# A change to a kernel

A Trainium2 kernel in raw Bass. Each change is traced through the code before it is run; then its result is given, and at the end why.

## The inputs

From the reference program:

~~~python
D_MODEL = 1024
BATCH = 1
SEQ = 512
DEPTH = 1
GLA_HEADS = 4
GLA_DK = D_MODEL // 2 // GLA_HEADS
GLA_DV = D_MODEL // GLA_HEADS
GLA_QK_W = GLA_HEADS * GLA_DK
GLA_V_W = GLA_HEADS * GLA_DV
GLA_GATE_RANK = 16
GLA_GATE_NORMALIZER = 16.0
GLA_LOG_GATE_MIN = -0.5
GLA_CHUNK = 64
SWA_HEADS = 8
SWA_KV_HEADS = 2
SWA_HEAD_DIM = 128
SWA_Q_W = SWA_HEADS * SWA_HEAD_DIM
SWA_KV_W = SWA_KV_HEADS * SWA_HEAD_DIM
SWA_WINDOW = 128
SWA_BLOCK = 128
ROPE_THETA = 10000.0
D_FF = -(-8 * D_MODEL // (3 * 256)) * 256
NORM_EPS = 1e-6
IN_SPLITS = (GLA_QK_W, GLA_QK_W, GLA_V_W, GLA_V_W, GLA_GATE_RANK, GLA_GATE_RANK,
             SWA_Q_W, SWA_KV_W, SWA_KV_W, D_MODEL, D_MODEL)
D_IN = sum(IN_SPLITS)
MEM_LEN = 256
DA_HEADS = 8
DA_HEAD_DIM = 64
DA_QK = DA_HEADS * 2 * DA_HEAD_DIM
DA_V = DA_HEADS * 2 * DA_HEAD_DIM
Q_BLOCK = 128
SSD_EXPAND = 2
SSD_INNER = SSD_EXPAND * D_MODEL
SSD_HEAD_DIM = 64
SSD_HEADS = SSD_INNER // SSD_HEAD_DIM
SSD_GROUPS = 4
SSD_STATE = 128
def setup_inputs(seed=0):
    out = dict(first_inputs(seed))
    for name, value in second_inputs(seed + 1).items():
        if name != "x":
            out[name + "_2"] = value
    return out
def setup_inputs(seed=0):
    import zlib
    import numpy as np
    out = dict(_drawn_inputs(seed))
    spreads = {}
    factors = {'gla_gate_bias_fwd': 8.0,
     'gla_gate_bias_bwd': 8.0,
     'gla_out_norm_g': 5.75,
     'swa_q_norm_g': 8.0,
     'swa_k_norm_g': 8.0,
     'swa_sinks': 8.0,
     'norm_ffn_g': 2.925,
     'ffn1_pre_g_2': 4.055,
     'ffn1_post_g_2': 5.74,
     'mix_pre_g_2': 2.84,
     'mix_post_g_2': 4.493,
     'b_gate_2': 8.0,
     'da_lambda_q1_2': 4.701,
     'da_lambda_k1_2': 8.0,
     'da_subln_g_2': 20.886,
     'ssd_conv_b_2': 4.117,
     'ssd_norm_g_2': 15.7,
     'xa_pre_g_2': 5.467,
     'xa_post_g_2': 25.931,
     'mem_norm_g_2': 3.531,
     'ffn2_pre_g_2': 40.06,
     'ffn2_post_g_2': 200.0,
     'ssd_D_2': 8.0}
    for name, (base, spread) in spreads.items():
        noise = np.random.default_rng([zlib.crc32(name.encode()), seed]).standard_normal(out[name].shape)
        drawn = base * np.exp(spread * noise) if base else spread * noise
        out[name] = __import__('jax').numpy.asarray(drawn.astype(out[name].dtype))
    for name, factor in factors.items():
        out[name] = (out[name] * factor).astype(out[name].dtype)
    return out
~~~

## The kernel

This version passes the check below. Parts that the changes do not touch are left out, as marked.

~~~python
from collections import namedtuple
from contextlib import ExitStack
import numpy as np
import concourse.bass as bass
from concourse import mybir
F32 = mybir.dt.float32
F32R = mybir.dt.float32r
ACT = mybir.ActivationFunctionType
ALU = mybir.AluOpType
AX = mybir.AxisListType.X
P = 128
S = 512
# ... lines 13 to 24 left out
SSD_GROUPS, SSD_HEADS, SSD_P, SSD_STATE = 4, 32, 64, 128
# ... lines 26 to 48 left out
def alloc(nc, ctx, c):
# ... lines 50 to 65 left out
    c.hi_done = ctx.enter_context(nc.semaphore("w_hi_done"))
    c.lo_done = ctx.enter_context(nc.semaphore("w_lo_done"))
# ... lines 68 to 90 left out
def stream_loads(c, sp, stream, following, after=None):
# ... lines 92 to 181 left out
    sem = lambda name: held.enter_context(c.nc.semaphore(tag + name))
# ... lines 183 to 196 left out
        sb, ps, sem = local(c, ctx)
# ... lines 198 to 239 left out
        sem, sb = local(c, ctx)[2], local(c, room)[0]
# ... lines 241 to 284 left out
        sb, ps, sem = local(c, ctx)
# ... lines 286 to 308 left out
        sb, ps, sem = local(c, ctx)
# ... lines 310 to 327 left out
def trunk_programs(c, ctx, room, merged, merged_done, streams, following, gains, parts, y, root_x, banks, lam, dead):
# ... lines 329 to 336 left out
    sem, sb = local(c, ctx)[2], local(c, room)[0]
# ... lines 338 to 507 left out
    def vector(dve):
        def pair(i, n, units, gain):
            for t in range(2):
# ... lines 511 to 517 left out
                dve.sem_inc(root.x_done, 1)
                split_lo(c, dve, i, last)
                root.split_lo(dve, 2 * i + t, KC * n, gain)
        def gate_up(i, f):
# ... lines 522 to 525 left out
            dve.sem_inc(c.acc_free[0], 1)
# ... lines 527 to 581 left out
def front_programs(c, ctx, phase, inputs, gate_inputs, y_hi, y_lo):
    sb, ps, sem = local(c, ctx)
# ... lines 584 to 607 left out
    low_done, lr_done, z_done, clamped, softplus, gated, cum_done = (
# ... lines 609 to 612 left out
    kv_done, states, out_done, squared, total, rstd_done, y_done, y_hi_done, y_lo_done, chain, log_done = (
# ... lines 614 to 620 left out
    def y_split_hi(act, i):
        for e in range(2):
            act.wait_ge(y_done, 2 * i + e + 1)
# ... lines 624 to 651 left out
    def tensor(pe):
# ... lines 653 to 679 left out
        def gate_z(i):
# ... lines 681 to 685 left out
            for d in range(2):
                pe.matmul(b[(0 if i == 0 else 2) + d][:], ups[32 * d:32 * d + 16, i * P:(i + 1) * P], lr[32 * d:32 * d + 16, :],
                          start=True, stop=True).then_inc(z_done, 1)
        def score(i):
            pe.wait_ge(ready, 6 * (i + 1))
            if i > 0:
                pe.wait_ge(y_done, 2 * i)
# ... lines 693 to 784 left out
    def scalar(act):
# ... lines 786 to 837 left out
        def output_gate(i, e):
            wait_tile(c, act, 0, 6 * i + 4 + e)
            if e == 0:
                act.wait_ge(y_done, 2 * i)
            act.activation(gate[:, e, :], c.acc[e][:], ACT.Silu).then_inc(c.acc_free[e], 1)
            wait_evacuated(c, act, 0, 6 * i + 4 + e)
            act.sem_inc(gate_done, 1)
# ... lines 845 to 917 left out
    def vector(dve):
# ... lines 919 to 949 left out
        def rooted(to, k, scale=1.0):
            wait_tile(c, dve, 0, k)
            return dve.scalar_tensor_tensor(to, c.acc[k % 2][:], scale, rstd0[:], ALU.mult, ALU.mult).then_inc(c.acc_free[k % 2], 1)
        def clamp(i):
            if i >= 2:
                dve.wait_ge(exps, 4 * (i - 1))
            for d, bias in enumerate(("gla_gate_bias_fwd", "gla_gate_bias_bwd")):
                dve.wait_ge(z_done, 2 * i + d + 1)
# ... lines 958 to 1006 left out
        def normed_output(i):
            dve.wait_ge(rstd_done, i + 1)
            dve.wait_ge(gate_done, 2 * i + 2)
            for e in range(2):
                chained(dve.scalar_tensor_tensor(y[:, e, :], b[e][:], vec(c, "gla_out_norm_g", e), rstd[:],
                                                 ALU.mult, ALU.mult))
                dve.tensor_tensor(y[:, e, :], y[:, e, :], gate[:, e, :], ALU.mult).then_inc(y_done, 1)
# ... lines 1014 to 1016 left out
        for bank in range(2):
            dve.sem_inc(c.acc_free[bank], 1)
# ... lines 1019 to 1065 left out
        dve.sem_inc(gate_raw, 1)
# ... lines 1067 to 1074 left out
        dve.sem_inc(gate_raw, 1)
# ... lines 1076 to 1104 left out
class Attention:
    def __init__(self, c, ctx, keys, maps, dv, scale, bias, turns=2, places=None, banks=None):
        sb, ps, sem = local(c, ctx)
# ... lines 1108 to 1129 left out
    def start_pe(self, pe):
        pe.sem_inc(self.turned, 2 * NT)
        pe.sem_inc(self.outs, self.dv)
    def start_dve(self, dve):
        dve.sem_inc(self.read, 2)
        dve.sem_inc(self.y_free, self.dv)
    def start_act(self, act):
        act.sem_inc(self.pt_done, self.turns)
# ... lines 1138 to 1149 left out
    def maxima(self, dve, g, par, floor=3e38):
        dve.wait_ge(self.turned, (g + 1) * NT)
        for n in range(NT):
            count = self.keys[n][1] * P
            for m in range(self.maps):
                j = n * self.maps + m
                dve.wait_ge(self.scored, g * self.n + j + 1)
                dve.sem_inc(self.seen, 1)
# ... lines 1158 to 1196 left out
class GatedTiles:
    def __init__(self, c, ctx, y, out):
        sb, ps, sem = local(c, ctx)
# ... lines 1200 to 1212 left out
    def argument(self, dve, i, u, g):
# ... lines 1214 to 1218 left out
        dve.sem_inc(self.args, 1)
# ... lines 1220 to 1230 left out
def swa_programs(c, ctx, phase, y_hi, y_lo, tables, y_gla, part, linear):
    sb, ps, sem = local(c, ctx)
# ... lines 1233 to 1254 left out
        for to, src in zip((bias, cos, sin), tables):
# ... lines 1256 to 1310 left out
    def scalar(act):
# ... lines 1312 to 1314 left out
        act.sem_inc(mixed_free, 1)
# ... lines 1316 to 1446 left out
def mix_programs(c, ctx, phase, y, attended, before, out_hi, out_lo):
    sb, ps, sem = local(c, ctx)
    last_head, finish_hi, finish_lo, y_done = attended
# ... lines 1450 to 1454 left out
    def tensor(pe):
        enter(c, phase)
        multiply_tile(c, pe, 0, 0, 0, [(c.h_hi, c.h_lo)], between=last_head(pe, SWA_KV - 1))
        multiply_tile(c, pe, 0, 1, 1, [y], norm=Ready(y_done, 1))
# ... lines 1459 to 1498 left out
GH = SSD_HEADS // SSD_GROUPS
# ... lines 1500 to 1503 left out
        sb, ps, sem = local(c, ctx)
# ... lines 1505 to 1516 left out
        for to, src in zip((self.keep, self.last), self.sources):
# ... lines 1518 to 1563 left out
        to = (self.x, self.e)[n]
# ... lines 1565 to 1602 left out
def branch_programs(c, ctx, stream, following, places, y_hi, y_lo, causal, gain, part, steps, root_x, banks, lam, first_units, x_root):
    phase = (stream, following, c.unit, c.tile)
    c.unit, c.tile = c.unit + stream.n, c.tile + stream.tiles
    sb, ps, sem = local(c, ctx)
# ... lines 1607 to 1617 left out
    v_turned, squared, total, rstd_done, y_done, hi_done, lo_done, chain, scaled, v_done = (
# ... lines 1619 to 1726 left out
    def scalar(act):
        enter(c, phase)
        def take_v_tok(g):
# ... lines 1730 to 1732 left out
            act.sem_inc(v_done, 1)
# ... lines 1734 to 1741 left out
        def y_split(g):
            act.wait_ge(y_done, g + 1)
# ... lines 1744 to 1798 left out
    def vector(dve):
# ... lines 1800 to 1834 left out
        def normed_output(g):
# ... lines 1836 to 1841 left out
            dve.sem_inc(y_done, 1)
# ... lines 1843 to 1853 left out
        for g in range(H):
# ... lines 1855 to 1877 left out
            if g == STEPS_BEHIND:
                for n in range(2):
# ... lines 1880 to 1883 left out
                    dve.sem_inc(steps.halved, 1)
# ... lines 1885 to 1906 left out
        dve.wait_ge(gated, KC)
    return Programs(sync, tensor, scalar, vector, gpsimd)
def middle_block(c, ctx, front, swa, mix, merged, merged_done, streams, s_branch, following, gains, parts, part, places, causal, steps):
    sb, ps, sem = local(c, ctx)
    root_x = sb("root_x", [P, S])
    banks = [ps(f"bank{n}") for n in range(6)]
    lam = LambdaTerms(c, ctx, banks[5])
    sb("before_y", [P, LINE])
    dead, c.dead = c.dead, range(c.dead.stop, lam.products.num)
    with ExitStack() as room:
        trunk, first_units, x_root = trunk_programs(c, ctx, room, merged, merged_done, streams, s_branch, gains, parts, part, root_x, banks, lam, dead)
    y_hi, y_lo = (sb(name, [P, KC, S], F32R) for name in ("y_da_hi", "y_da_lo"))
    branch = branch_programs(c, ctx, s_branch, following, places, y_hi, y_lo, causal, gains[3], part, steps, root_x, banks,
                             lam, first_units, x_root)
    c.dead = range(c.dead.start, sem("end").num)
    end = c.unit, c.tile
    block = ctx.enter_context(c.nc.Block())
    @block.sync
    def _(sp):
        front.sync(sp)
        swa.sync(sp)
        mix.sync(sp)
        trunk.sync(sp)
        branch.sync(sp)
    @block.tensor
    def _(pe):
        front.tensor(pe)
        swa.tensor(pe)
        mix.tensor(pe)
        trunk.tensor(pe)
        branch.tensor(pe)
    @block.scalar
    def _(act):
        front.scalar(act)
        swa.scalar(act)
        mix.scalar(act)
        trunk.scalar(act)
        branch.scalar(act)
    @block.vector
    def _(dve):
        front.vector(dve)
        swa.vector(dve)
        mix.vector(dve)
        trunk.vector(dve)
        branch.vector(dve)
    @block.gpsimd
    def _(pool):
        trunk.gpsimd(pool)
    c.unit, c.tile = end
def scan_units(a):
    order = [(n, g) for g in range(SSD_GROUPS) for n in ("b", "c", *(f"{n}{j}" for j in range(GH // 2) for n in "xz"))]
    index = {"b": 0, "c": 1, **{f"x{j}": 2 + j for j in range(4)}, **{f"z{j}": 6 + j for j in range(4)}}
    units = [(KC, lambda i, n=n, g=g: a["w_ssd"][g, index[n]]) for n, g in order]
    units += [(KC, lambda i, g=g: a["w_ssd_out"][g, 0]) for g in range(KC)]
    return units, {u: k for k, u in enumerate(order + [("gate", g) for g in range(KC)])}
EARLY = 6
HID = 110976
EARLY_AT = 209536
PLACES = {"y_ssd_lo": HID + 2560, "y_ssd_early": EARLY_AT, "heads_hi": HID, "heads_lo": HID + 16384, "keys": HID + 32768, "v_tok": HID + 40960, "v": HID + 49152,
          "q": HID + 53248, "s0": HID + 61440, "s1": HID + 65536, "mem_h_hi": HID + 69632, "mem_h_lo": HID + 77824,
          "pt": HID + 86016}
@programs
def scan_programs(c, ctx, phase, places, tok, scratch, part, y_out, gates, y_split):
    sb, ps, sem = local(c, ctx)
    GP, G = GH // 2, SSD_GROUPS
    u, conv = sb("conv_in", [P, 2, LINE + S]), sb("conv", [P, 2, S])
    xs, zs = sb("xs", [P, 2, S]), sb("z_silu", [P, 2, S])
    b_, c_, b_tok = sb("b", [P, S]), sb("c", [P, S]), sb("b_tok", [P, NT, P])
    cb, decay, m = sb("cb", [P, NT, P]), sb("decay", [P, 2, S]), sb("m", [P, 2, S])
    xdt, xend, state = sb("x_dt", [P, NT, P]), sb("x_to_end", [P, 3, P]), sb("state", [P, 3, P])
    moved, pair_decay, sq, rstd = sb("moved", [P, S]), sb("pair_decay", [P, S]), sb("sq", [P, S]), sb("rstd", [P, S])
    mask = sb("mask", [P, P])
    rows, pair_rows = sb("rows", [P, 2, 2, S]), sb("pair_rows", [P, 2, S])
    y_low, early = y_split
    early_hi, early_lo = sem("early_hi"), sem("early_lo")
    px, pst, pb, pn, pd, po = (ps(n) for n in ("px", "pst", "pb", "pn", "pd", "po"))
    mask_in, padded, rows_in = sem("mask_in"), sem("padded"), [sem("rows0"), sem("rows1")]
    taken, convolved, chain, silued, z_done = sem("taken"), sem("conv"), sem("chain"), sem("silu"), sem("z_silu")
    b_turned, b_tok_done, cb_raw, cb_done = sem("b_turned"), sem("b_tok"), sem("cb_raw"), sem("cb")
    turned, x_dt, x_end, state_raw, states = sem("x_turned"), sem("x_dt"), sem("x_end"), sem("state_raw"), sem("states")
# ... lines 1987 to 1992 stand in the diff
    CONV = ["b", "c"] + [f"x{j}" for j in range(GP)]
    small = lambda name, n: c.small[:, SMALL[name][0] + n:SMALL[name][0] + n + 1]
    by_head = lambda ap: ap.rearrange("p t (h d) -> p t h d", h=2)
    rate = lambda i, j, kind, n: tok[:, i, kind, 0:n, 2 * j:2 * j + 2].unsqueeze(3).to_broadcast([P, n, 2, SSD_P])
    def sync(sp):
        enter(c, phase)
        def load_rows(p):
            s, (i, j) = p % 2, divmod(p, GP)
            sp.dma_start(rows[:, s], scratch[i, j].unsqueeze(0).to_broadcast([P, 2, S])).then_inc(rows_in[s], 16)
            for h in range(2):
                sp.dma_start(pair_rows[64 * h:64 * h + 64, s, :],
                             scratch[i, j, h].unsqueeze(0).to_broadcast([64, S])).then_inc(rows_in[s], 16)
        behind = {places[f"x{j + 1}", i] if j + 1 < GP else places["b", i + 1]: GP * i + j
                  for i in range(G) for j in range(GP) if GP * i + j + 2 < GP * G}
        n = c.stream.n
        for k in range(n):
            ahead, unit = (c.stream, k + 2) if k + 2 < n else (c.following, k + 2 - n)
            chunks, src = ahead.units[unit]
            load_unit(c, sp, k % 2, chunks, src(0), 2 * (c.unit + k) + 1, c.stream.units[k][0])
            if k == 1:
                sp.dma_start(mask[:], c.fwd_mask).then_inc(mask_in, 16)
                load_rows(0)
                load_rows(1)
            if k in behind:
                sp.wait_ge(pair_decayed, behind[k] + 1)
                load_rows(behind[k] + 2)
    def tensor(pe):
        enter(c, phase)
        def unit(name, i, between=None):
            k = places[name, i]
            multiply_tile(c, pe, 0, k, k, [(c.h_hi, c.h_lo)], between=between)
        def turn_b(i):
            pe.wait_ge(silued, 6 * i + 1)
            if i > 0:
                pe.wait_ge(cb_done, i)
            for t in range(NT):
                mm = pe.transpose(pb[:, at(t)], b_[:, at(t)], c.ident[:])
            mm.then_inc(b_turned, 1)
        def c_by_b(i):
            pe.wait_ge(silued, 6 * i + 2)
            pe.wait_ge(b_tok_done, i + 1)
            for t in range(NT):
                mm = pe.matmul(pb[:, at(t)], b_[:, at(t)], c_[:, at(t)], start=True, stop=True)
            mm.then_inc(cb_raw, 1)
        def turn_x(p):
            i, j = divmod(p, GP)
            pe.wait_ge(silued, 6 * i + 3 + j)
            if p > 0:
                pe.wait_ge(x_dt, p)
            for t in range(NT):
                mm = pe.transpose(px[:, at(t)], xs[:, j % 2, at(t)], c.ident[:])
            mm.then_inc(turned, 1)
        def make_states(p):
            pe.wait_ge(x_end, p + 1)
            if p > 0:
                pe.wait_ge(states, 5 * p)
            for t in range(3):
                mm = pe.matmul(pst[:, at(t)], b_tok[:, t, :], xend[:, t, :], start=True, stop=True)
            mm.then_inc(state_raw, 1)
        def outputs(p):
            pe.wait_ge(states, 5 * (p + 1))
            if p > 0:
                pe.wait_ge(moved_done, p)
                pe.wait_ge(skip_done, p)
            for t in range(1, NT):
                mm = pe.matmul(po[:, at(t)], state[:, t - 1, :], c_[:, at(t)], start=True, stop=True)
            mm.then_inc(off_done, 1)
            pe.wait_ge(weighed, p + 1)
            for t in range(NT):
                for h in range(2):
                    mm = pe.matmul(pd[64 * h:64 * h + 64, at(t)], xdt[:, t, SSD_P * h:SSD_P * (h + 1)],
                                   m[:, h, at(t)], start=True, stop=True)
            mm.then_inc(diag_done, 1)
        def mean_square(i):
            pe.wait_ge(summed, GP * (i + 1))
            if i > 0:
                pe.wait_ge(rstd_done, i)
            pe.matmul(pn[:], c.ones[:], squares[:], start=True, stop=True).then_inc(total, 1)
        def between(behind):
            def steps(chunk):
# ... lines 2073 to 2075 left out
        for i in range(G):
            p = GP * i
# ... lines 2078 to 2088 left out
            for j in range(2, GP):
                unit(f"x{j}", i, between({0: [(turn_x, p + j - 1)], 6: [(make_states, p + j - 1)]}))
                unit(f"z{j}", i, between({5: [(outputs, p + j - 1)]}))
        p = GP * G
# ... lines 2093 to 2095 left out
        unit("gate", 3, between({5: [(mean_square, G - 1)]}))
        for g in range(4, KC):
            unit("gate", g)
    def scalar(act):
# ... lines 2100 to 2109 left out
        def silu(name, i):
# ... lines 2111 to 2114 left out
            if n == 1 and i > 0:
                act.wait_ge(off_done, GP * i)
            if n >= 2 and GP * i + n - 2 >= 2:
                act.wait_ge(skip_done, GP * i + n - 3)
            to = (b_[:], c_[:])[n] if n < 2 else xs[:, n % 2, :]
            act.activation(to, conv[:, n % 2, :], ACT.Silu).then_inc(silued, 1)
        def z_silu(j, i):
            k, p = places[f"z{j}", i], GP * i + j
            wait_tile(c, act, 0, k)
            if p >= 2:
                act.wait_ge(y_done, p - 1)
            act.activation(zs[:, j % 2, :], c.acc[k % 2][:], ACT.Silu).then_inc(c.acc_free[k % 2], 1)
            wait_evacuated(c, act, 0, k)
            act.sem_inc(z_done, 1)
            split_hi(c, act, 0, k)
        def decays(p):
            i, j = divmod(p, GP)
# ... lines 2132 to 2139 left out
            if p > 0:
                act.wait_ge(moved_done, p)
            act.activation(pair_decay[:], pair_rows[:, p % 2, :], ACT.Exp).then_inc(pair_decayed, 1)
        def square(p):
            i, j = divmod(p, GP)
            act.wait_ge(y_done, p + 1)
            act.wait_ge(summed, p)
            if j == 0:
                if i > 0:
                    act.wait_ge(total, i)
                act.activation(squares[:], y_out[:, p, :], ACT.Square).then_inc(summed, 1)
            else:
                act.activation(sq[:], y_out[:, p, :], ACT.Square).then_inc(squared, 1)
        def root(i):
            act.wait_ge(total, i + 1)
            if i > 0:
                act.wait_ge(y_out_done, GP * i)
# ... lines 2157 to 2169 left out
        for i in range(G):
# ... lines 2171 to 2177 left out
            for j in range(GP):
# ... lines 2179 to 2182 left out
                if j == 0 and i > 0:
                    square(GP * i - 1)
                z_silu(j, i)
                act.preload_act_table_set(EXP_LN_SET)
                decays(GP * i + j)
                if j > 0:
                    square(GP * i + j - 1)
# ... lines 2190 to 2194 left out
        square(GP * G - 1)
        gate(2)
        act.preload_act_table_set(EXP_LN_SET)
        root(G - 1)
        act.preload_act_table(ACT.Sigmoid)
        for g in range(3, KC):
            gate(g)
            if g < KC - 1:
                for p in (2 * g - 6, 2 * g - 5):
                    if p < EARLY:
                        act.activation(early[:, p, :], y_out[:, p, :], ACT.Copy).then_inc(early_hi, 1)
    def vector(dve):
        enter(c, phase)
        n_ = [0]
        def convolve(name, i):
            n = CONV.index(name)
            dve.wait_ge(taken, 6 * i + n + 1)
            wait_evacuated(c, dve, 0, places[name, i])
            for k in (2, 1, 0):
                ins = dve.scalar_tensor_tensor(conv[:, n % 2, :], u[:, n % 2, k:k + S], small("ssd_conv_w_2", 24 * i + 6 * k + n),
                                               conv[:, n % 2, :], ALU.mult, ALU.add)
                if k:
                    n_[0] += 1
                    ins.then_inc(chain, 1)
                    dve.wait_ge(chain, n_[0])
                else:
                    ins.then_inc(convolved, 1)
        def low(name, i):
            split_lo(c, dve, 0, places[name, i])
        def mask_cb(i):
            dve.wait_ge(cb_raw, i + 1)
            dve.tensor_tensor(cb[:], pb[:].rearrange("p (t l) -> p t l", t=NT),
                              mask[:].unsqueeze(1).to_broadcast([P, NT, P]), ALU.mult).then_inc(cb_done, 1)
        def cut(p):
            i, j = divmod(p, GP)
            dve.wait_ge(rows_in[p % 2], 48 * (p // 2 + 1))
            for h in range(2):
                by_chunk = rows[:, p % 2, h].rearrange("p (t l) -> p t l", t=NT)
                ins = dve.tensor_tensor(by_chunk, by_chunk, tok[:, i, SUM, :, 2 * j + h:2 * j + h + 1].to_broadcast([P, NT, P]), ALU.min)
            ins.then_inc(cut_done, 1)
        def weigh(p):
            dve.wait_ge(decayed, p + 1)
            if p % GP == 0:
                dve.wait_ge(cb_done, p // GP + 1)
            if p > 0:
                dve.wait_ge(diag_done, p)
            dve.tensor_tensor(m[:], decay[:], cb[:].rearrange("p t l -> p (t l)").unsqueeze(1).to_broadcast([P, 2, S]),
                              ALU.mult).then_inc(weighed, 1)
        def scale_x(p):
            i, j = divmod(p, GP)
            dve.wait_ge(turned, p + 1)
            if p > 0:
                dve.wait_ge(diag_done, p)
            dve.tensor_tensor(by_head(xdt[:]), by_head(px[:].rearrange("p (t l) -> p t l", t=NT)), rate(i, j, DT, NT),
                              ALU.mult).then_inc(x_dt, 1)
            dve.wait_ge(x_dt, p + 1)
            if p > 0:
                dve.wait_ge(state_raw, p)
            dve.tensor_tensor(by_head(xend[:]), by_head(xdt[:, 0:3]), rate(i, j, TO_END, 3), ALU.mult).then_inc(x_end, 1)
        def make_states(p):
            i, j = divmod(p, GP)
            dve.wait_ge(state_raw, p + 1)
            if p > 0:
                dve.wait_ge(off_done, p)
            dve.tensor_copy(state[:, 0, :], pst[:, at(0)]).then_inc(states, 1)
            for t in (1, 2):
                dve.wait_ge(states, 5 * p + (1 if t == 1 else 3))
                for h in range(2):
                    cols, r = slice(SSD_P * h, SSD_P * (h + 1)), 2 * j + h
                    dve.scalar_tensor_tensor(state[:, t, cols], state[:, t - 1, cols], tok[:, i, WHOLE, t, r:r + 1],
                                             pst[:, t * P + SSD_P * h:t * P + SSD_P * (h + 1)],
                                             ALU.mult, ALU.add).then_inc(states, 1)
        def finish(p):
            i, j = divmod(p, GP)
            dve.wait_ge(off_done, p + 1)
            dve.wait_ge(pair_decayed, p + 1)
            if p > 0:
                dve.wait_ge(joined, p)
            dve.tensor_tensor(moved[:, P:], po[:, P:], pair_decay[:, P:], ALU.mult).then_inc(moved_done, 1)
            dve.wait_ge(diag_done, p + 1)
# ... lines 2275 to 2280 stand in the diff
                dve.wait_ge(squared, (GP - 1) * i + j)
                dve.wait_ge(summed, p)
                dve.tensor_tensor(squares[:], squares[:], sq[:], ALU.add).then_inc(summed, 1)
        def normed_output(i):
            dve.wait_ge(rstd_done, i + 1)
            for p in range(GP * i, GP * (i + 1)):
                dve.scalar_tensor_tensor(y_out[:, p, :], y_out[:, p, :], small("ssd_norm_g_2", p), rstd[:],
                                         ALU.mult, ALU.mult).then_inc(y_out_done, 1)
        dve.memset(u[:, :, 0:3], 0.0).then_inc(padded, 1)
        dve.wait_ge(c.used, c.unit)
        dve.tensor_tensor(part[:, KC - 1, :], part[:, KC - 1, :], c.acc[1][:], ALU.mult).then_inc(c.acc_free[1], 1)
        for h, cols in unit_halves(KC):
            dve.wait_ge(c.hi_done, 2 * (c.unit + 1) + 1 + h)
            dve.tensor_tensor(c.w_lo[:, 1, cols], c.raw[:, 1, cols], c.w_hi[:, 1, cols].bitcast(F32),
                              ALU.subtract).then_inc(c.lo_done, 1)
        dve.wait_ge(padded, 1)
        dve.wait_ge(mask_in, 16)
        for i in range(G):
            p = GP * i
            convolve("b", i)
# ... lines 2301 to 2306 stand in the diff
                convolve(f"x{j}", i)
                low(f"x{j}", i)
                cut(p + j)
# ... lines 2310 to 2315 stand in the diff
                make_states(p + j)
                weigh(p + j)
                if p + j > 0:
                    gather(p + j - 1)
                if j == 2 and i > 0:
# ... lines 2321 to 2326 stand in the diff
        low("gate", 3)
        normed_output(G - 1)
        for g in range(4, KC):
            low("gate", g)
            for p in (2 * g - 8, 2 * g - 7):
                if p < EARLY:
                    dve.wait_ge(early_hi, p + 1)
                    dve.tensor_tensor(y_low[:, p, :], y_out[:, p, :], early[:, p, :].bitcast(F32),
                                      ALU.subtract).then_inc(early_lo, 1)
# ... lines 2336 to 2348 stand in the diff
    y_low, early = split
    early_lo, y_out_done = scanned
    low = [y_low[:, n * KC:(n + 1) * KC, :] for n in range(2)]
    high = [c.h_hi, c.h_lo]
    memory = MemoryNorm(c, ctx, *memory)
    sb, ps, sem = local(c, ctx)
    hi_done, lo_done, sum_done = sem("y_hi"), sem("y_lo"), sem("sum")
    class Halves:
        def ready(self, pe, k):
            if k < EARLY:
                pe.wait_ge(early_lo, k + 1)
            else:
                pe.wait_ge(lo_done, k - EARLY + 1)
    class FirstHigh:
        def __getitem__(self, at):
            rows, j, cols = at
            return (early if j < EARLY else c.h_hi)[rows, j, cols]
    def sync(sp):
        enter(c, phase)
        n = c.stream.n
        for k in range(n):
            ahead, unit = (c.stream, k + 2) if k + 2 < n else (c.following, k + 2 - n)
            chunks, src = ahead.units[unit]
            load_unit(c, sp, k % 2, chunks, src(0), 2 * (c.unit + k) + 1, c.stream.units[k][0])
            if k == 1:
                memory.on_sync(sp)
    def tensor(pe):
        enter(c, phase)
        for g in range(KC):
            multiply_tile(c, pe, 0, 2 * g, g, list(zip([FirstHigh(), c.h_lo], low)), norm=Halves() if g == 0 else None)
            if g == 3:
                memory.on_tensor(pe)
    def scalar(act):
        enter(c, phase)
        act.wait_ge(c.used, c.unit)
        act.wait_ge(y_out_done, 2 * KC)
        for k in range(EARLY, 2 * KC):
            act.activation(high[k // KC][:, k % KC, :], y[:, k, :], ACT.Copy).then_inc(hi_done, 1)
        for k in range(2 * KC):
            split_hi(c, act, 0, k)
            if k in (2, 3):
                memory.square(act, k - 2)
            if k == 7:
                act.preload_act_table_set(EXP_LN_SET)
                memory.roots(act)
            if k in (9, 11):
                memory.take_hi(act, (k - 9) // 2)
    def vector(dve):
        enter(c, phase)
        for k in range(EARLY, 2 * KC):
            dve.wait_ge(hi_done, k - EARLY + 1)
            dve.tensor_tensor(low[k // KC][:, k % KC, :], y[:, k, :], high[k // KC][:, k % KC, :].bitcast(F32),
                              ALU.subtract).then_inc(lo_done, 1)
        for g in range(KC):
            split_lo(c, dve, 0, 2 * g)
            if g == 2:
                memory.add(dve)
            if g in (4, 5):
                memory.normalize(dve, g - 4)
            if g in (5, 6):
                memory.take_lo(dve, g - 5)
            wait_tile(c, dve, 0, 2 * g + 1)
            dve.tensor_tensor(gates[:, g, :], gates[:, g, :], c.acc[g % 2][:], ALU.mult).then_inc(c.acc_free[g % 2], 1)
            wait_evacuated(c, dve, 0, g)
            dve.tensor_tensor(part[:, g, :], part[:, g, :], gates[:, g, :], ALU.add).then_inc(sum_done, 1)
            split_lo(c, dve, 0, 2 * g + 1)
    return Programs(sync, tensor, scalar, vector, None), (sum_done, memory.lo_done)
def cross_units(a):
    heads = range(1, XA_HEADS)
    order = ([("k", 0, e) for e in range(2)] + [("mo", t) for t in range(KC)] + [("v", 0, e) for e in range(2)]
             + [(n, g, e) for g in heads for n in "kv" for e in range(2)]
             + [("q", g, e) for g in range(XA_HEADS) for e in range(2)]
             + [("xo", t) for t in range(4)] + [("xo", t, n) for n in range(2) for t in range(4, KC)])
    def source(name, n, *rest):
        if name in ("mo", "xo"):
            return a["w_mix_out_2" if name == "mo" else "w_xo"][n]
        return a["w_xa"][n // 2, 6 * (n % 2) + 2 * "kvq".index(name) + rest[0]]
    return [(KC, lambda i, u=u: source(*u)) for u in order], {u: k for k, u in enumerate(order)}
def last_down_units(a, name, parts, whole):
    order = list(range(whole)) + 2 * list(range(whole, KC))
    return [(e - b, lambda i, t=t, b=b, e=e: a[name][t, :, b * P:e * P]) for t in order for b, e in parts]
def tail_programs(c, held, streams, places, parts, at, mem_h, y, gains, out, valued):
# ... lines 2431 to 2439 left out
    with ExitStack() as own:
        ctx = Scope(held, own)
        sb, ps, sem = local(c, ctx)
# ... lines 2443 to 2792 left out
        def vector(dve):
# ... lines 2794 to 2909 left out
            with dve.Fori(1, FFC) as i:
# ... lines 2911 to 2913 left out
                dve.sem_inc(c.acc_free[0], 1)
# ... lines 2915 to 3091 left out
    for to, gu, dn in (("", "w_ffn_in", "w_ffn_out"), ("1_2", "ffn1_w_gu_2", "ffn1_w_down_2"), ("2_2", "ffn2_w_gu_2", "ffn2_w_down_2")):
# ... lines 3093 to 3152 left out
~~~

## The check

Each version is built for the chip and then run in the instruction-level simulator with its race detector on. The run must end, and the outputs must be finite and agree with the reference within bounds. A version can fail by a data race, a semaphore race, a deadlock, NaN or inf, wrong values, a read of memory that it has not written, or a refusal by the build. The simulator fills memory that was never written with NaN and refuses most reads of bytes that still belong to an earlier tile.

## Change 1, to the kernel above

~~~diff
--- before.py
+++ after.py
@@ -1987,6 +1987,7 @@
     cut_done, decayed, pair_decayed, weighed = sem("cut"), sem("decay"), sem("pair_decay"), sem("m")
     off_done, diag_done, moved_done, skip_done, joined, y_done = (
         sem("off"), sem("diag"), sem("moved"), sem("skip"), sem("joined"), sem("y"))
+    cleared = sem("cleared")
     squared, total, log_done, rstd_done, y_out_done = sem("squared"), sem("total"), sem("log"), sem("rstd"), sem("y_out")
     squares, summed = c.ssq, sem("summed")
     at = lambda t: slice(t * P, (t + 1) * P)
@@ -2275,6 +2276,15 @@
             dve.wait_ge(silued, 6 * i + 3 + j)
             dve.scalar_tensor_tensor(y_out[:, p, :], xs[:, j % 2, :], small("ssd_D_2", p), pd[:],
                                      ALU.mult, ALU.add).then_inc(skip_done, 1)
+            if p == 0:
+                dve.wait_ge(cleared, 1)
+            dve.wait_ge(moved_done, p + 1)
+            dve.wait_ge(skip_done, p + 1)
+            dve.tensor_tensor(y_out[:, p, P:], y_out[:, p, P:], moved[:, P:], ALU.add).then_inc(joined, 1)
+        def by_silu(p):
+            dve.wait_ge(joined, p + 1)
+            dve.wait_ge(z_done, p + 1)
+            dve.tensor_tensor(y_out[:, p, :], y_out[:, p, :], zs[:, p % 2, :], ALU.mult).then_inc(y_done, 1)
         def gather(p):
             i, j = divmod(p, GP)
             if j > 0:
@@ -2301,6 +2311,7 @@
             low("b", i)
             if i > 0:
                 finish(p - 1)
+                by_silu(p - 1)
             convolve("c", i)
             low("c", i)
             for j in range(GP):
@@ -2310,6 +2321,8 @@
                 if j > 0:
                     finish(p + j - 1)
                 low(f"z{j}", i)
+                if j > 0:
+                    by_silu(p + j - 1)
                 if j == 0:
                     mask_cb(i)
                 scale_x(p + j)
@@ -2321,6 +2334,7 @@
                     normed_output(i - 1)
         low("gate", 0)
         finish(GP * G - 1)
+        by_silu(GP * G - 1)
         low("gate", 1)
         low("gate", 2)
         gather(GP * G - 1)
@@ -2336,13 +2350,7 @@
     def gpsimd(pool):
         enter(c, phase)
         pool.sem_clear(c.dead)
-        for p in range(GP * G):
-            pool.wait_ge(moved_done, p + 1)
-            pool.wait_ge(skip_done, p + 1)
-            pool.tensor_tensor(y_out[:, p, P:], y_out[:, p, P:], moved[:, P:], ALU.add).then_inc(joined, 1)
-            pool.wait_ge(joined, p + 1)
-            pool.wait_ge(z_done, p + 1)
-            pool.tensor_tensor(y_out[:, p, :], y_out[:, p, :], zs[:, p % 2, :], ALU.mult).then_inc(y_done, 1)
+        pool.sem_inc(cleared, 1)
     return Programs(sync, tensor, scalar, vector, gpsimd), (early_lo, y_out_done)
 @programs
 def values_programs(c, ctx, phase, y, split, scanned, gates, part, memory):
~~~

### Trace

**Step 1. The hunks.**
- Hunk 1 adds `cleared = sem("cleared")`, one more semaphore, requested after `y_done`.
- Hunk 2 appends to DVE's `finish(p)` a wait on `cleared`, waits on `moved_done` and `skip_done`, and the add into `y_out[:, p, P:]` that increments `joined`. It also adds `by_silu(p)`, which waits `joined` and `z_done`, multiplies by `zs[:, p % 2]` and increments `y_done`.
- Hunk 3 calls `by_silu(p - 1)` after `finish(p - 1)` at the start of a group.
- Hunk 4 calls `by_silu(p + j - 1)` after `low(f"z{j}", i)`.
- Hunk 5 calls `by_silu(15)` after `finish(15)`.
- Hunk 6 removes the Pool loop over 16 pairs, keeps `sem_clear(c.dead)`, and adds `pool.sem_inc(cleared, 1)`.

**Step 2. Waits that left Pool.** The removed block waited `moved_done p+1`, `skip_done p+1`, `joined p+1` and `z_done p+1`. All four reappear on DVE with the same thresholds. Increments still total 16 for `joined` and 16 for `y_done`, now from one engine, so no threshold can be met by a mixture of sources.

**Step 3. Same-engine hazards on DVE.** The Trainium skill's Vector engine page says that the drain does not make a same-engine read-after-write safe. Does each new read have a completion wait?
- The add reads `y_out[:, p, P:]`, written by the `scalar_tensor_tensor` that increments `skip_done`; `dve.wait_ge(skip_done, p + 1)` precedes it.
- It reads `moved`, covered by `wait_ge(moved_done, p + 1)`.
- `by_silu` reads columns P: after `wait_ge(joined, p + 1)`. Columns 0:P come from the skip write, already waited for.
- For p = 1, `finish(1)` overwrites `moved` only after `wait_ge(joined, 1)`, which the kept `if p > 0` line supplies. For p = 15 it is `joined` 15.

Every pair is closed by a named wait.

**Step 4. `zs` and `y_out` against ScalarE.** `z_silu` for pair p writes `zs[:, p % 2]` after `y_done >= p-1`, so `by_silu(p-2)` has finished with that half. `by_silu(p)` reads it after `z_done` p+1. Is `z_done` itself a completion signal? `z_silu` puts `wait_evacuated` between the activation and `act.sem_inc(z_done, 1)`. The helper's body is left out, but neither it nor this producer is altered. `square(p)` reads `y_out` after `y_done` p+1. `normed_output(i)` rewrites `y_out` after `rstd_done`, which depends on `total` and hence on `summed`, reached after the squares of that group.

**Step 5. Can DVE block ScalarE in a circle?** In iteration j of group i, with p = 4i, `by_silu(p+j-1)` waits `z_done` p+j, which is `z_silu(j-1, i)`.
- i=0, j=1: `by_silu(0)` needs `z_done` 1. `z_silu(0,0)` has no `y_done` wait. `low("z1", 0)` before it may need ScalarE's split in `z_silu(1,0)`, pair 1, which also has none.
- i=0, j=2: `low("z2", 0)` may need `z_silu(2,0)`, which waits `y_done >= 1`. `by_silu(0)` ran in iteration 1.
- j=3: `z_silu(3,0)` waits `y_done >= 2`; `by_silu(1)` ran in iteration 2.

ScalarE then runs `square(p+j-1)` after `z_silu(j)` and `decays(p+j)`. It needs `y_done` p+j, from `by_silu(p+j-1)`, which waits for nothing later than `z_silu(j)`. `gather(p+j-1)`, which waits for that square, stands after `by_silu` on DVE.

**Step 6. Group boundary.** At i = 1, p = 4, DVE runs `finish(3)`, then `by_silu(3)`, waiting `z_done` 4. `z_silu(3,0)` needs `y_done >= 2`, supplied already. ScalarE's printed `if j == 0 and i > 0: square(3)` needs `y_done` 4, now given before `convolve("c", 1)`. Next, `z_silu(0,1)`, pair 4, needs `y_done >= 3`, and `z_silu(1,1)` needs 4; both are met before `low("z1", 1)`. The same holds at p = 8 and 12. Last trip: `finish(15)`, `by_silu(15)` with `z_done` 16 from `z_silu(3,3)`, which needs `y_done` 14 from iteration i=3, j=3. `square(15)` and `gather(15)` come afterwards.

**Step 7. Circle through TensorE.** `outputs(p)` waits `moved_done` p and `skip_done` p, both incremented in `finish(p-1)` ahead of its new add. `mean_square(i)` waits `summed` 4(i+1). None depends on the new instructions except through `y_done` and the squares, in the order of steps 5 and 6. The extra waits `moved_done` and `skip_done` inside `finish` concern DVE's own instructions already issued.

**Step 8. What was the Pool chain also ordering?** Formerly Pool cleared `c.dead` before its first `joined`, and DVE's `finish(1)` waited on it, putting the clear behind later work. Now Pool has no data work here. `sem_clear` and `sem_inc(cleared)` stand in that order on Pool's sequencer, and `if p == 0: dve.wait_ge(cleared, 1)` precedes the first `joined`. The link is kept, and ScalarE obtains it through `y_done` as before. `cleared` receives one increment and has one threshold. Could `c.dead` contain `cleared`? `middle_block` ends the range at `sem("end").num`, while `cleared` is requested later inside `scan_programs`; whether `c.dead` is moved again in between is not printed.

**Step 9. Pool now runs ahead.** Pool no longer waits for pair 15 before later Pool code. `values_programs` returns `None` for gpsimd, so the next Pool work is in left-out code. A later clear of scan semaphores could not have leaned on the old loop alone: after `y_done` 16 the scan still waits on `total`, `rstd_done` and `early_hi`. Such a clear would already need a later signal or a block end. The deciding lines are not printed.

**Step 10. Legality and count.** Both moved operations have two fp32 SBUF inputs starting at partition 0, in one quadrant, with SBUF output; VectorE allows this. The in-place output has identical addresses, and `tensor_tensor` has no 2-port mode. One more semaphore counts against the 256 on the core, of which some are reserved; the total cannot be formed from the printed lines.

**Step 11. Weighing.** No fault is certain on the printed lines. The riskiest new access is DVE's in-place add on `y_out[:, p, P:]` just after its own skip write, closed by `dve.wait_ge(skip_done, p + 1)`. What remains is unseen: later Pool code that leaned on the old waits (a semaphore race), and the semaphore count. The forecast is a pass.

Verdict before the run: it passes the check (chance of passing: 85 in 100).

### Result

The version passed the check.

## Why change 1 passed

A near version failed with a semaphore race:

~~~text
SemaphoreRace: PE (I-14283) increments semaphore 251:20_turned from 0 to 8 but is not ordered after Pool (I-20377), which cleared it: on hardware the increment may land before that and be discarded.
~~~

From that version to this one:

~~~diff
--- before.py
+++ after.py
@@ -1988,4 +1988,5 @@
     off_done, diag_done, moved_done, skip_done, joined, y_done = (
         sem("off"), sem("diag"), sem("moved"), sem("skip"), sem("joined"), sem("y"))
+    cleared = sem("cleared")
     squared, total, log_done, rstd_done, y_out_done = sem("squared"), sem("total"), sem("log"), sem("rstd"), sem("y_out")
     squares, summed = c.ssq, sem("summed")
@@ -2276,4 +2277,6 @@
             dve.scalar_tensor_tensor(y_out[:, p, :], xs[:, j % 2, :], small("ssd_D_2", p), pd[:],
                                      ALU.mult, ALU.add).then_inc(skip_done, 1)
+            if p == 0:
+                dve.wait_ge(cleared, 1)
             dve.wait_ge(moved_done, p + 1)
             dve.wait_ge(skip_done, p + 1)
@@ -2348,4 +2351,5 @@
         enter(c, phase)
         pool.sem_clear(c.dead)
+        pool.sem_inc(cleared, 1)
     return Programs(sync, tensor, scalar, vector, gpsimd), (early_lo, y_out_done)
 @programs
~~~

The danger lies in `pool.sem_clear(c.dead)`: freed semaphore numbers are cleared on Pool, and other engines reuse them later. In the kernel before the change, Pool's own additions carried the order. Its first `joined` followed the clear, and DVE's `finish(1)` waited `joined` 1 before `moved_done` 2, which PE's `outputs(2)` awaits. With the additions on DVE, `joined` no longer involves Pool.

The near version had no replacement. PE increments `20_turned` from 0 to 8. The line is likely `pe.sem_inc(self.turned, 2 * NT)` in `start_pe`, and the clear likely `pool.sem_clear(c.dead)`. The message says the increment "is not ordered after Pool" and may be discarded.

This version adds `pool.sem_inc(cleared, 1)` after the clear and `dve.wait_ge(cleared, 1)` at `p == 0`, before the first `joined`. The order then runs Pool, DVE `finish(0)`, `moved_done` 2 and `skip_done` 2 from `finish(1)`, then PE `outputs(2)`. ScalarE gets it through `y_done`.

The rule comes from the message: an increment of a reused semaphore must be ordered after its clear. The data hazards close through the waits on `moved_done`, `skip_done`, `joined`, `z_done` and `y_done`. The skill's Vector engine page is why the same-engine waits before a read, on `moved_done`, `skip_done` and `joined`, matter.

On a chip. No chip run of this version is shown, and a pass in the simulator leaves that open.

The trace in hindsight. The forecast was right. Step 8 decided it, by tying `cleared` to the first `joined`. Its phrase "putting the clear behind later work" is reversed: the wait put later DVE work behind the clear. Step 6 is false in "needs `y_done` 14 from iteration i=3, j=3": `y_done` 14 comes from `by_silu(13)`, called at i=3, j=2. That is before `low("z3", 3)`, so no circle forms. Step 7 is false in saying that none of those waits depends on the new instructions except through `y_done` and the squares: `outputs(2)` waits `moved_done` 2 from `finish(1)`, which waits `joined` 1 from the new add in `finish(0)`.

Step 8's doubt whether `c.dead` contains `cleared`, step 9's later Pool code and step 10's semaphore count rested on left-out lines. The passing run reports no fault from any of them in the simulator. Step 9 feared later Pool clears; the near version's message names a PE increment unordered after a Pool clear, likely this one, which step 8's link closes.

To carry over. When compute moves off the engine that also clears reused semaphores, list the orderings its removed increments gave other engines. Then check that a signal issued after the clear still reaches each engine that increments a reused number.
